# A change to a kernel

A Trainium2 kernel in raw Bass. Each change is traced through the code before it is run; then its result is given, and at the end why.

## The inputs

From the reference program:

~~~python
D_MODEL = 2048
BATCH = 1
SEQ = 256
DEPTH = 1
DEC_BATCH = 8
DEC_SEQ = 8
PAST_LEN = 1024
PAGE_SIZE = 128
N_HEADS = 16
HEAD_DIM = 64
KV_HEADS = 4
NSA_WIDTH = N_HEADS * HEAD_DIM
KV_WIDTH = KV_HEADS * HEAD_DIM
ROT_DIM = HEAD_DIM // 4
ROPE_THETA = 500000.0
L_CMP = 32
STRIDE = 16
CMP_R = L_CMP // STRIDE
CMP_HIDDEN = 128
L_SEL = 64
SEL_RATIO = L_SEL // STRIDE
SEL_INNER = (L_SEL - L_CMP) // STRIDE + 1
TOP_N = 16
WINDOW = 512
WIN_QB = 128
SEL_QB = 32
SGU_WIDTH = D_MODEL // 2
SGU_GROUPS = 8
SGU_GROUP_DIM = SGU_WIDTH // SGU_GROUPS
CHUNK = 128
MIX_WIDTH = NSA_WIDTH + SGU_WIDTH
IN_COLS = NSA_WIDTH + 6 * KV_WIDTH + 3 * N_HEADS + 2 * SGU_WIDTH
N_MEM = 256
MEM_HEADS = 4
MEM_HEAD_DIM = 128
MEM_WIDTH = MEM_HEADS * MEM_HEAD_DIM
N_GROUPS = 4
EXPERTS_PER_GROUP = 4
N_EXPERTS = N_GROUPS * EXPERTS_PER_GROUP
TOP_K_IN_GROUP = 2
EXPERT_FF = 512
EPS = 1e-6
NEG_INF = -1e30
BIG = 1e9
kernel_name = 'nsa_gmlp_hybrid_step'
~~~

The reference program's inputs, by name, type and shape:

~~~text
x_prompt: float32 [1, 256, 2048]
x_sample: float32 [8, 8, 2048]
cache_cmp_k: float32 [1, 80, 128, 4, 64]
cache_cmp_v: float32 [1, 80, 128, 4, 64]
cache_sel_k: float32 [1, 80, 128, 4, 64]
cache_sel_v: float32 [1, 80, 128, 4, 64]
cache_win_k: float32 [1, 8, 512, 4, 64]
cache_win_v: float32 [1, 8, 512, 4, 64]
cache_mem_k: float32 [1, 8, 256, 4, 128]
cache_mem_v: float32 [1, 8, 256, 4, 128]
page_table: int32 [8, 8]
mem_prompt: float32 [1, 256, 2048]
w_in: float32 [1, 2048, 4656]
g_attn_norm: float32 [1, 2048]
pe_cmp_k: float32 [1, 32, 64]
w_cmp_k1: float32 [1, 2048, 128]
w_cmp_k2: float32 [1, 128, 64]
pe_cmp_v: float32 [1, 32, 64]
w_cmp_v1: float32 [1, 2048, 128]
w_cmp_v2: float32 [1, 128, 64]
g_sgu_v: float32 [1, 1024]
w_sgu: float32 [1, 8, 128, 128]
b_sgu: float32 [1, 8, 128]
g_nsa_out: float32 [1, 1024]
g_sgu_out: float32 [1, 1024]
w_out: float32 [1, 2048, 2048]
g_mem_norm: float32 [1, 2048]
g_mem_src: float32 [1, 2048]
w_mem_q: float32 [1, 2048, 512]
w_mem_k: float32 [1, 2048, 512]
w_mem_v: float32 [1, 2048, 512]
w_mem_o: float32 [1, 512, 2048]
g_moe_norm: float32 [1, 2048]
w_router_group: float32 [1, 2048, 4]
w_router_expert: float32 [1, 2048, 16]
w_exp_gate: float32 [1, 16, 2048, 512]
w_exp_up: float32 [1, 16, 2048, 512]
w_exp_down: float32 [1, 16, 512, 2048]
g_final: float32 [2048]
~~~

## The kernel

This version passes the check below. Parts that the changes do not touch are left out, as marked.

~~~python
from contextlib import ExitStack, contextmanager
import concourse.bass as bass
import numpy as np
from concourse import mybir
F32 = mybir.dt.float32
I32 = mybir.dt.int32
ALU = mybir.AluOpType
ACT = mybir.ActivationFunctionType
AX = mybir.AxisListType.X
D = 2048
P = 128
KC = D // P
# ... lines 13 to 15 left out
NS = NB * NT
# ... lines 17 to 36 left out
IN_COLS = 4656
NMEM = 256
MH = 4
# ... lines 40 to 107 left out
def trunk(nc, A, out, scratch, const_at):
    top = ExitStack()
    with top:
# ... lines 111 to 122 left out
        bank = [bank2[i // 2][:, 512 * (i % 2):512 * (i % 2) + 512] for i in range(8)]
# ... lines 124 to 143 left out
            def _(sp):
                sp.dma_start(const[:, :], A["const"]).then_inc(const_loaded, 16)
                for dst, src in ((gain_attn, "g_attn_norm"), (gain_src, "g_mem_src"), (gain_mem, "g_mem_norm"),
                                 (gain_moe, "g_moe_norm")):
                    sp.dma_start(dst[:, :], A[src][0].rearrange("(p c) -> p c", c=KC)).then_inc(const_loaded, 16)
                sp.dma_start(gain_mix[0:64, :], A["g_nsa_out"][0].rearrange("(p c) -> p c", c=KC)).then_inc(const_loaded, 16)
                sp.dma_start(gain_mix[64:128, :], A["g_sgu_out"][0].rearrange("(p c) -> p c", c=KC)).then_inc(const_loaded, 16)
                sp.wait_ge(const_loaded, 16 * 7)
        def norm_transpose(tag, tiles, segs, stores=(), ahead=(), last=()):
            n, ns, width = len(tiles), len(segs), segs[0][1] - segs[0][0]
# ... lines 154 to 156 left out
            with ExitStack() as scope:
                hn = sb(scope, tag + "_hn", [P, 2, D])
                junk = hn[:, 1, 0:width]
# ... lines 160 to 162 left out
                def _(act):
                    for i, (src, _, _, loaded) in enumerate(tiles):
                        if loaded:
                            act.wait_ge(*loaded)
                        for j, (a, b) in enumerate(segs):
                            k = i * ns + j
                            if k:
                                act.wait_ge(squared, k)
                            act.activation(junk, src[:, a:b], ACT.Square,
                                           accum_out=ms[:, k:k + 1]).then_inc(squared, 1)
                    act.wait_ge(scaled, 1)
                    act.activation(ms[:, :], ms[:, :], ACT.Sqrt).then_inc(rooted, 1)
                @block.vector
                def _(dve):
                    own = dve_steps.on(dve)
                    dve.wait_ge(squared, n * ns)
                    dve.tensor_scalar(ms[:, :], ms[:, :], 1.0 / width, EPS, ALU.mult, ALU.add).then_inc(scaled, 1)
# ... lines 180 to 203 left out
                def _(pe):
                    for i in range(n):
                        pe.wait_ge(normed, ns * (i + 1))
                        if i >= 2:
                            pe.wait_ge(drained, 4 * (i - 1))
                        for c in range(KC):
                            mm = pe.transpose(bank[(i % 2) * 4 + c // 4][:, (c % 4) * P:(c % 4) * P + P],
                                              hn[:, i % 2, c:D:KC], ident)
                            if c % 4 == 3:
                                mm.then_inc(turned, 1)
                if stores or ahead or last:
                    @block.sync
                    def _(sp):
                        for dst, src, loaded in ahead:
                            sp.dma_start(dst, src).then_inc(loaded, 16)
                        for i, (dst, rows) in enumerate(stores):
                            sp.wait_ge(normed, ns * (i + 1))
                            sp.dma_start(dst, hn[0:rows, i % 2, :]).then_inc(stored[i % 2], 16)
                        for v in range(2):
                            if stores:
                                sp.wait_ge(stored[v], 16 * ((len(stores) + 1 - v) // 2))
                        for dst, src, loaded in last:
                            sp.dma_start(dst, src).then_inc(loaded, 16)
        def transpose_jobs(tag, jobs, loads=(), after=None):
            turned = [sem(tag + f"_turned{v}") for v in range(2)]
            copied = [sem(tag + f"_copied{v}") for v in range(2)]
            loaded = sem(tag + "_loaded")
            with nc.Block() as block:
                @block.sync
                def _(sp):
                    for dst, src in loads:
                        sp.dma_start(dst, src).then_inc(loaded, 16)
                @block.tensor
                def _(pe):
                    if loads:
                        pe.wait_ge(loaded, 16 * len(loads))
                    if after:
                        pe.wait_ge(*after)
                    for n, (blocks, _) in enumerate(jobs):
                        b = n % 4
                        if n >= 4:
                            pe.wait_ge(copied[n % 2], n // 2 - 1)
                        for rows, cols, off, src in blocks:
                            mm = pe.transpose(bank[b][0:cols, off:off + rows], src, ident[0:rows, 0:rows])
                        mm.then_inc(turned[n % 2], 1)
                def copies(eng, copy, v):
                    for n, (_, pairs) in enumerate(jobs):
                        if n % 2 != v:
                            continue
                        eng.wait_ge(turned[v], n // 2 + 1)
                        for dst, view in pairs:
                            ins = copy(dst, view(bank[n % 4]))
                        ins.then_inc(copied[v], 1)
                @block.scalar
                def _(act):
                    copies(act, act.copy, 0)
                @block.vector
                def _(dve):
                    copies(dve, dve.tensor_copy, 1)
        def project(tag, hT, toks, plan, wbuf, residual=False, chunks=KC, aside=None, first=None, x_loaded=None):
            loaded = [first if first and u == 0 else sem(tag + f"_w_loaded{u}") for u in range(2)]
            ready = [sem(tag + f"_ready{u}") for u in range(2)]
            copied = [sem(tag + f"_copied{u}") for u in range(2)]
            pairs, tile_of, peeled = plan
            def tiles(eng, body):
                if pairs:
                    with eng.Fori(0, pairs) as i:
                        for u in range(2):
                            body(u, i, *tile_of(i, u))
                for n, tile in enumerate(peeled):
                    body(n % 2, pairs + n // 2, *tile)
            with nc.Block() as block:
                @block.sync
                def _(sp):
                    def load(u, i, w, width, dst):
                        sp.wait_ge(ready[u], i * toks)
                        sp.dma_start(wbuf[u][:, 0:chunks, 0:width], w).then_inc(loaded[u], 16)
                    if not first:
                        tiles(sp, load)
                        return
                    if pairs:
                        w, width, _ = tile_of(0, 1)
                        sp.dma_start(wbuf[1][:, 0:chunks, 0:width], w).then_inc(loaded[1], 16)
                        with sp.Fori(1, pairs) as i:
                            for u in range(2):
                                load(u, i, *tile_of(i, u))
                    for n, tile in enumerate(peeled):
                        if pairs or n:
                            load(n % 2, pairs + n // 2, *tile)
                @block.tensor
                def _(pe):
                    def multiply(u, i, w, width, dst):
                        pe.wait_ge(loaded[u], i * 16 + 16)
# ... lines 297 to 304 stand in the diff
                def _(act):
                    if residual:
                        return
                    if aside:
                        act.wait_ge(ready[0], 1)
                        aside(act)
# ... lines 311 to 317 stand in the diff
                    if x_loaded:
                        dve.wait_ge(*x_loaded)
# ... lines 320 to 327 stand in the diff
        w_view = lambda name: A[name][0].rearrange("(p c) n -> p c n", c=KC)
        with ExitStack() as scope:
            hmT = sb(scope, "hmT", [P, KC, NMEM])
            wbuf = [sb(scope, f"w_mem{u}", [P, KC, 512]) for u in range(2)]
            mem_w_loaded = sem("mem_w_loaded")
            with ExitStack() as inner:
                mem_x = sb(inner, "mem_x", [P, 2, D])
                mem_loaded = sem("mem_loaded")
                with nc.Block() as block:
                    @block.sync
                    def _(sp):
                        sp.dma_start(mem_x[:, :, :], A["mem_prompt"][0].rearrange("(r p) n -> p r n", p=P)).then_inc(mem_loaded, 16)
                norm_transpose("mem_src", [(mem_x[:, r, :], gain_src, hmT[:, :, r * P:(r + 1) * P], (mem_loaded, 16))
                                           for r in range(2)], [(0, D)], ahead=[(wbuf[0][:, :, :], w_view("w_mem_k"), mem_w_loaded)])
            project("mem_kv", hmT, 2, (0, None, [
                (w_view("w_mem_k"), 512, lambda r: mem_kv[:, r, 0:512]),
                (w_view("w_mem_v"), 512, lambda r: mem_kv[:, r, 512:1024])]), wbuf, first=mem_w_loaded)
        attn = top.enter_context(ExitStack())
        Z = sb(attn, "Z", [P, TILES, IN_COLS])
        with ExitStack() as scope:
            hT = sb(scope, "hT", [P, KC, TILES * P])
            wbuf = [sb(scope, "w_in0", [P, KC, 512])]
            w_in = w_view("w_in")
            w_in_loaded = sem("w_in_loaded")
            with ExitStack() as inner:
                x0 = sb(inner, "x0", [P, TILES, D])
                x_loaded = sem("x_loaded")
                with nc.Block() as block:
                    @block.sync
                    def _(sp):
                        sp.dma_start(x0[0:NS, 2, :], A["x_sample"].rearrange("b t n -> (b t) n")).then_inc(x_loaded, 16)
                        for r in range(2):
                            sp.dma_start(x0[:, r, :], A["x_prompt"][0, r * P:(r + 1) * P, :]).then_inc(x_loaded, 16)
# ... lines 361 to 366 stand in the diff
            wbuf.append(sb(scope, "w_in1", [P, KC, 512]))
            def shift_windows(act):
                for cache, dst in (("cache_win_k", "win_k_s"), ("cache_win_v", "win_v_s")):
                    act.dma_start(out[dst][0, :, 0:WIN - NT].rearrange("b (s t) g d -> b s (t g d)", s=NT),
                                  A[cache][0, :, NT:WIN].rearrange("b (s t) g d -> b s (t g d)", s=NT)).then_inc(window_out, 16)
            project("w_in", hT, TILES, (4, lambda i, u: (w_in[:, :, bass.ds(i * 1024 + u * 512, 512)], 512,
                                                       lambda r: Z[:, r, bass.ds(i * 1024 + u * 512, 512)]), [
                (w_in[:, :, 4096:4608], 512, lambda r: Z[:, r, 4096:4608]),
                (w_in[:, :, 4608:IN_COLS], 48, lambda r: Z[:, r, 4608:IN_COLS])]), wbuf, aside=shift_windows, first=w_in_loaded)
        qT = sb(attn, "qT", [P, 8, TILES * P])
        qrT = sb(attn, "qrT", [P, 8, TILES * P])
        kT = sb(attn, "kT", [P, 4, TILES * P])
        state_out = sem("state_out")
        with ExitStack() as scope:
            QQ = sb(scope, "QQ", [P, TILES, 1024])
            QR = sb(scope, "QR", [P, TILES, 1024])
            vgain = sb(scope, "vgain", [P, SW])
            with ExitStack() as inner:
                ta = sb(inner, "rope_a", [P, 256])
                tb = sb(inner, "rope_b", [P, 256])
                vjunk = sb(inner, "vjunk", [P, SW])
                vms = sb(inner, "vms", [P, TILES])
                q_copied, v_squared, v_scaled, v_rooted = (sem(x) for x in ("q_copied", "v_squared", "v_scaled", "v_rooted"))
                roped, gated, v_ready, vgain_loaded = (sem(x) for x in ("roped", "gated", "v_ready", "vgain_loaded"))
                block = inner.enter_context(nc.Block())
                @block.scalar
                def _(act):
                    own = act_steps.on(act)
                    for r in range(TILES):
                        for c in range(2):
                            a = C_Q + 512 * c
                            for dst in (QR, QQ):
                                act.copy(dst[:, r, 512 * c:512 * c + 512].rearrange("p (j g d) -> p g j d", j=NJ, g=2),
                                         Z[:, r, a:a + 512].rearrange("p (g j d) -> p g j d", j=NJ, g=2)).then_inc(q_copied, 1)
                    own.link(act.activation(Z[:, :, C_U:IN_COLS], Z[:, :, C_U:IN_COLS], ACT.Gelu_apprx_tanh))
                    for r in range(TILES):
                        if r:
                            act.wait_ge(v_squared, r)
                        act.activation(vjunk[:, :], Z[:, r, C_V:C_V + SW], ACT.Square,
                                       accum_out=vms[:, r:r + 1]).then_inc(v_squared, 1)
                    act.activation(Z[:, :, C_G:C_G + 48], Z[:, :, C_G:C_G + 48], ACT.Sigmoid).then_inc(gated, 1)
                    act.wait_ge(v_scaled, 1)
                    act.activation(vms[:, :], vms[:, :], ACT.Sqrt).then_inc(v_rooted, 1)
                @block.vector
                def _(dve):
                    own = dve_steps.on(dve)
                    cos2 = cst("cos2", to="p (r n) -> p r n", r=TILES)
                    sin2 = cst("sin2", to="p (r n) -> p r n", r=TILES)
                    def rope(x, r, n, like):
                        def over(v):
                            while len(v.shape) < len(x.shape):
                                v = v.unsqueeze(1)
                            return v.to_broadcast(list(x.shape[:-1]) + [v.shape[-1]])
                        a, b = like(ta[:, 0:n * ROT]), like(tb[:, 0:n * ROT])
                        dve.tensor_tensor(a, x, over(cos2[:, r, :]), ALU.mult)
                        ix = tuple([slice(None)] * (len(x.shape) - 1))
                        dve.tensor_tensor(b[ix + (slice(0, 8),)], x[ix + (slice(8, 16),)], over(sin2[:, r, 0:8]), ALU.mult)
                        own.link(dve.tensor_tensor(b[ix + (slice(8, 16),)], x[ix + (slice(0, 8),)], over(sin2[:, r, 8:16]), ALU.mult))
                        own.link(dve.tensor_tensor(x, a, b, ALU.add))
                    dve.wait_ge(q_copied, 4 * TILES)
                    for r in range(TILES):
                        rope(QR[:, r, :].rearrange("p (h d) -> p h d", d=HD)[:, :, 0:ROT], r, NH,
                             lambda v: v.rearrange("p (h d) -> p h d", d=ROT))
                        rope(Z[:, r, C_KS:C_KS + 1024].rearrange("p (k h d) -> p k h d", k=2, d=HD)[:, :, 0:NG, 0:ROT], r, 2 * NG,
# ... lines 431 to 433 left out
                    dve.tensor_scalar(vms[:, :], vms[:, :], 1.0 / SW, EPS, ALU.mult, ALU.add).then_inc(v_scaled, 1)
# ... lines 435 to 437 left out
                    for r in range(TILES):
                        v = Z[:, r, C_V:C_V + SW]
# ... lines 440 to 442 left out
                def _(sp):
# ... lines 444 to 448 left out
                    def state(kind, col):
                        for r in range(2):
                            store(out[kind + "_p"][0, 0, r * P:(r + 1) * P].rearrange("r g d -> r (g d)"),
                                         Z[:, r, col:col + KVW])
                    def state_s(kind, col):
                        store(out[kind + "_s"][0].rearrange("b t g d -> (b t) (g d)"),
                                     Z[0:NS, 2, col:col + KVW])
# ... lines 456 to 467 left out
                    for kind, col in (("win_k_s", C_KW), ("win_v_s", C_VW)):
                        for b in range(NB):
                            store(out[kind][0, b, WIN - NT:WIN].rearrange("t g d -> t (g d)"),
                                         Z[b * NT:(b + 1) * NT, 2, col:col + KVW])
                    sp.wait_ge(gated, 1)
                    store(scratch["gates"], Z[0:NS, 2, C_G:C_G + 48])
                    sp.wait_ge(v_ready, TILES)
                    store(out["sgu_v_s"][0].rearrange("b t n -> (b t) n"), Z[0:NS, 2, C_V:C_V + SW])
# ... lines 476 to 479 left out
            for r in range(TILES):
# ... lines 481 to 485 left out
                jobs.append(([(P, P, n * P, Z[:, r, col:col + P]) for n, col in enumerate((C_KS, C_KS + P, C_KW, C_KW + P))],
# ... lines 487 to 498 left out
        with ExitStack() as scope:
# ... lines 500 to 526 left out
            with nc.Block() as block:
# ... lines 528 to 607 left out
                def regroup(eng, copy, v, turn):
# ... lines 609 to 611 left out
                    copy(rawg[0:n, v, :].rearrange("p (g s d) -> p g s d", g=NG, d=HD),
                         raw[0:n, v, :].rearrange("p (s g d) -> p g s d", g=NG, d=HD)).then_inc(regrouped[v], 1)
                def copy_blocks(eng, copy, v, turn, u):
                    wide = 4 * (NSUBP if is_prompt(turn) else P)
                    for k in range(4):
                        q = 2 * k + v
                        eng.wait_ge(sub_turned[v][k // 2], turn * 2 + k % 2 + 1)
                        copy(subT[:, u, q, 0:wide], bank[q % 4][:, 0:wide]).then_inc(sub_copied[v], 1)
                @block.scalar
                def _(act):
                    def step(turn, u, i, left):
                        if left > 0:
                            copy_blocks(act, act.copy, 0, turn + 1, 1 - u)
                        if left > 1:
                            regroup(act, act.copy, 0, turn + 2)
                        cols = NG * NCP if is_prompt(turn) else 2 * NG * NCS
                        act.wait_ge(hid_summed, turn + 1)
                        act.wait_ge(kv_made, turn)
                        act.activation(hid[:, 0:cols], bank[4][:, 0:cols], ACT.Silu, bias=pe_bias[:, u:u + 1]).then_inc(hid_ready, 1)
                    act.wait_ge(pe_ready, 1)
                    regroup(act, act.copy, 0, 0)
                    copy_blocks(act, act.copy, 0, 0, 0)
                    regroup(act, act.copy, 0, 1)
                    turns(act, step)
# ... lines 636 to 671 left out
        with ExitStack() as scope:
# ... lines 673 to 680 left out
            with nc.Block() as block:
                @block.sync
                def _(sp):
                    for h in range(NH):
                        sp.dma_start(gates_ht[h * NT:(h + 1) * NT, :, :],
                                     scratch["gates"][:, 3 * h:3 * h + 3].rearrange("(b t) c -> t b c", b=NB)).then_inc(gates_loaded, 16)
                @block.vector
                def _(dve):
# ... lines 689 to 709 left out
                    own.link(dve.tensor_tensor(ps[:, 0], inner[:, :, :, 0], inner[:, :, :, 1], ALU.add))
                    own.link(dve.tensor_tensor(ps[:, 1], ps[:, 0], inner[:, :, :, 2], ALU.add))
# ... lines 712 to 724 left out
                def _(act):
                    act.wait_ge(cmp_centred, 1)
                    act.activation(pc[:, :, :], sc[:, :, :], ACT.Exp).then_inc(cmp_exp, 1)
                @block.tensor
                def _(pe):
                    pe.wait_ge(bd_ready, 8)
                    for b in range(NB):
                        for c in range(2):
                            mm = pe.matmul(bank[0][:, NCS * b:NCS * b + NCS], q_bd[:, c, b, :], kcT[:, c, NCS * b:NCS * b + NCS],
                                           start=(c == 0), stop=(c == 1))
                    mm.then_inc(cmp_scored, 1)
                    pe.wait_ge(cmp_prob, 1)
                    pe.matmul(bank[1][:, 0:NB * NCS], cst("group"), pc[:, :, :].rearrange("p b n -> p (b n)"),
                              start=True, stop=True).then_inc(cmp_grouped, 1)
                    pe.wait_ge(cmp_gated, 1)
                    for b in range(NB):
                        mm = pe.transpose(bank[2 + b // 4][0:NCS, (b % 4) * P:(b % 4) * P + P], sc[:, b, :], ident)
                    mm.then_inc(cmp_turned, 1)
        with ExitStack() as scope:
# ... lines 744 to 767 left out
            with nc.Block() as block:
                @block.sync
                def _(sp):
                    def load(b, u, i, left):
                        ids = [sp.value_load(pages[0:1, bass.ds(b * NPG + j, 1)], min_val=0, max_val=A["cache_sel_k"].shape[1] - 1)
                               for j in range(NPG)]
                        for kind in "kv":
                            if kind == "k":
                                sp.wait_ge(k_turned[1], b * 3)
                                to, done = k_in[:, :, :], k_loaded
                            else:
                                sp.wait_ge(o_made[u], i)
                                to, done = v_in[:, u, :, :], v_loaded[u]
                            for j in range(NPG):
                                sp.dma_start(to[:, j, :], A["cache_sel_" + kind][0, bass.ds(ids[j], 1)].rearrange("o p g d -> (o p) (g d)")).then_inc(done, 16)
                            sp.dma_start(to[:, NPG:12, :], A["cache_win_" + kind][0, bass.ds(b, 1)].rearrange("o (n p) g d -> p (o n) (g d)", p=P)).then_inc(done, 16)
                    samples(sp, load)
# ... lines 785 to 789 left out
                def _(pe):
# ... lines 791 to 816 left out
                    def step(b, u, i, left):
                        if left:
                            scores(b + 1)
                        for n, blocks in enumerate(PBLOCKS):
# ... lines 821 to 824 left out
                            for k, (slot, off, width) in enumerate(blocks):
                                mm = pe.transpose(bank[6 + n % 2][0:width, k * P:k * P + P], s[:, u, off:off + width], ident)
# ... lines 827 to 833 left out
                        for c in range(2):
                            cols = slice(c * P, c * P + P)
                            terms = [(v_in[:, u, n, cols], pT[:, n, :]) for n in range(8)] \
                                + [(Z[0:NS, 2, C_VS + c * P:C_VS + c * P + P], pT[0:NS, 8, :])] \
                                + [(v_in[:, u, 8 + n, cols], pT[:, 9 + n, :]) for n in range(4)] \
                                + [(Z[0:NS, 2, C_VW + c * P:C_VW + c * P + P], pT[0:NS, 13, :])] \
# ... lines 840 to 847 left out
                def copy_keys(eng, copy, v, b):
                    for n, (c, m) in enumerate(KBLOCKS):
                        if n % 2 == v:
                            eng.wait_ge(k_turned[v], b * 3 + n // 2 + 1)
                            copy(keyT[:, c, 512 * m:512 * m + 512], bank[4 + v]).then_inc(k_copied[v], 1)
                BRANCHES = ((0, S_W), (S_W, S_W + WIN + NS))
                @block.scalar
                def _(act):
# ... lines 856 to 860 left out
                    def values(b):
                        act.copy(vc_now[:, :], vc[:, bass.ds(b, 1), :].rearrange("p o n -> p (o n)")).then_inc(vc_ready, 1)
                    copy_keys(act, act.copy, 0, 0)
                    values(0)
                    copy_keys(act, act.copy, 0, 1)
                    exps(0, 0)
                    def step(b, u, i, left):
                        for n, blocks in enumerate(PBLOCKS):
# ... lines 869 to 871 left out
                            for k in part:
                                act.copy(pT[0:NS, blocks[k][0], :], bank[6 + n % 2][0:NS, k * P:k * P + P])
                            a, z, slot = full[0], full[-1] + 1, blocks[full[0]][0]
                            act.copy(pT[:, slot:slot + z - a, :], bank[6 + n % 2][:, a * P:z * P].rearrange("p (k r) -> p k r", r=P)).then_inc(p_copied, 1)
# ... lines 876 to 879 left out
                        if left > 1:
                            copy_keys(act, act.copy, 0, b + 2)
                    samples(act, step)
                @block.vector
                def _(dve):
# ... lines 885 to 888 left out
                    def take(b, u):
# ... lines 890 to 892 left out
                        for a, width, src, mask in (
# ... lines 894 to 897 left out
                            dst = s[:, u, a:a + width]
                            if a == 0:
                                dst = dst.rearrange("p (k l) -> p k l", l=LSEL)
                            ins = dve.scalar_tensor_tensor(out=dst, in0=src, scalar=SCALE, in1=mask, op0=ALU.mult, op1=ALU.add)
# ... lines 902 to 942 left out
        with ExitStack() as scope:
# ... lines 944 to 950 left out
            turned, copied = sem("p_turned"), sem("p_copied")
# ... lines 952 to 960 left out
            with nc.Block() as block:
                @block.tensor
                def _(pe):
                    def scores(n):
                        r, g, kind = STEPS[n]
                        c, half = g // 2, slice(64 * (g % 2), 64 * (g % 2) + 64)
# ... lines 967 to 969 left out
                        if kind == 0:
                            if n >= 2:
                                pe.wait_ge(o_taken, n - 1)
                            for j in range(NJ):
                                pe.matmul(bank[4][:, NCP * j:NCP * j + NCP], qT[half, 4 * c + j, rows], kcT_p[half, c, :],
                                          start=True, stop=True)
                        for j in range(NJ):
                            mm = pe.matmul(bank2[kind][:, SEQ * j:SEQ * j + keys], qrT[half, 4 * c + j, rows],
                                           kT[half, 2 * kind + c, 0:keys], start=True, stop=True)
                        mm.then_inc(scored, 1)
                    def finish(n):
# ... lines 981 to 984 left out
                        for m, blocks in enumerate(blocks_of(r, kind)):
                            k = BEFORE[n] + m
                            if k >= 2:
                                pe.wait_ge(copied, k - 1)
                            for y, (_, src, width) in enumerate(blocks):
                                mm = pe.transpose(bank[6 + k % 2][0:width, y * P:y * P + P], src, ident)
                            mm.then_inc(turned, 1)
                        pe.wait_ge(copied, BEFORE[n + 1])
# ... lines 993 to 995 left out
                        for j in range(NJ):
                            for kt in range(r + 1):
                                mm = pe.matmul(bank[5][:, (kind * NJ + j) * HD:(kind * NJ + j) * HD + HD], pT[:, slot(r, kind, j, kt), :],
                                               Z[:, kt, col + HD * g:col + HD * g + HD], start=(kt == 0), stop=(kt == r))
# ... lines 1000 to 1010 left out
                def _(act):
# ... lines 1012 to 1021 left out
                    for n, (r, g, kind) in enumerate(STEPS):
                        for m, blocks in enumerate(blocks_of(r, kind)):
                            act.wait_ge(turned, BEFORE[n] + m + 1)
                            w, first = blocks[0][2], blocks[0][0]
                            act.copy(pT[0:w, first:first + len(blocks), :],
                                     bank[6 + (BEFORE[n] + m) % 2][0:w, 0:len(blocks) * P].rearrange("p (k r) -> p k r", r=P)).then_inc(copied, 1)
# ... lines 1028 to 1030 left out
                def _(pool):
                    for n, (r, g, kind) in enumerate(STEPS):
                        if kind == 0:
                            c_mul = cst("cmp_mul", to="p (r k) -> p r k", r=2)[:, r, :].unsqueeze(1).to_broadcast([P, NJ, NCP])
                            pool.wait_ge(exp_c_ready, n // 2 + 1)
                            pool.tensor_tensor(s_c[:, :, :], s_c[:, :, :], c_mul, ALU.mult).then_inc(c_ready, 1)
                @block.vector
                def _(dve):
                    own = dve_steps.on(dve)
                    def take(n):
# ... lines 1041 to 1044 left out
                        if kind == 0:
                            c_add = cst("cmp_add", to="p (r k) -> p r k", r=2)[:, r, :].unsqueeze(1).to_broadcast([P, NJ, NCP])
                            dve.scalar_tensor_tensor(out=s_c[:, :, :], in0=bank[4][:, 0:NJ * NCP].rearrange("p (j k) -> p j k", j=NJ),
                                                     scalar=SCALE, in1=c_add, op0=ALU.mult, op1=ALU.add)
                        dve.scalar_tensor_tensor(out=s[:, kind, :, 0:keys], in0=bank2[kind][:, :].rearrange("p (j k) -> p j k", j=NJ)[:, :, 0:keys],
                                                 scalar=SCALE, in1=causal, op0=ALU.mult, op1=ALU.add).then_inc(s_taken, 1)
# ... lines 1051 to 1056 left out
                    def weigh(n):
# ... lines 1058 to 1066 left out
                        gate = Z[:, r, C_G + 12 * g:C_G + 12 * g + 12].rearrange("p (j c) -> p c j", c=3)
# ... lines 1068 to 1077 left out
                        if kind == 0:
                            own.link(dve.tensor_tensor(o_part[:, 0, :], o_part[:, 0, :], o_part[:, 2, :], ALU.add))
                        else:
                            own.link(dve.tensor_tensor(mix[:, r, 256 * g:256 * g + 256], o_part[:, 0, :], o_part[:, 1, :], ALU.add))
# ... lines 1082 to 1086 left out
        with ExitStack() as scope:
# ... lines 1088 to 1104 left out
            with nc.Block() as block:
                @block.gpsimd
                def _(pool):
                    pool.memset(mix[NS:P, 2, :], 0.0)
                @block.vector
                def _(dve):
# ... lines 1111 to 1118 left out
                    for r in range(TILES):
                        rows = P if r < 2 else NS
                        dve.wait_ge(mixed, r + 1)
                        for g in range(SG):
                            bias = bT[:, g:g + 1] if r < 2 else rep[:, SG * NT + g:SG * NT + g + 1]
                            b = (0, 2, 5)[r] + g // 4
                            dve.scalar_tensor_tensor(out=mix[0:rows, r, SW + P * g:SW + P * g + P], in0=bank[b][0:rows, P * (g % 4):P * (g % 4) + P],
                                                     scalar=bias, in1=Z[0:rows, r, C_U + P * g:C_U + P * g + P], op0=ALU.add, op1=ALU.mult)
                @block.tensor
                def _(pe):
# ... lines 1129 to 1133 left out
                    for r in range(TILES):
# ... lines 1135 to 1137 left out
                        for g in range(SG):
                            b = (0, 2, 5)[r] + g // 4
                            lhsT = wsT[:, g, :] if r < 2 else bd[:, g].rearrange("p b t -> p (b t)")
                            mm = pe.matmul(bank[b][0:rows, P * (g % 4):P * (g % 4) + P], lhsT,
                                           Z[0:rows, r, C_V + P * g:C_V + P * g + P], start=True, stop=True)
# ... lines 1143 to 1149 left out
        wbuf = [sb(w_out_scope, f"w_out{u}", [P, KC, 512]) for u in range(2)]
        with nc.Block() as block:
            @block.sync
            def _(sp):
                sp.dma_start(x[0:NS, 2, :], A["x_sample"].rearrange("b t n -> (b t) n")).then_inc(x_again, 16)
                sp.dma_start(x[:, 0:2, :], A["x_prompt"][0].rearrange("(r p) n -> p r n", p=P)).then_inc(x_again, 16)
                sp.dma_start(wbuf[0][:, :, :], w_view("w_out")[:, :, 0:512]).then_inc(w_out_loaded, 16)
            @block.vector
            def _(dve):
                dve.memset(x[NS:P, 2, :], 0.0)
        norm_transpose("mix", [(mix[:, r, :], gain_mix, mixT[:, :, r * P:(r + 1) * P], None) for r in range(TILES)],
                       [(0, SW), (SW, D)])
        with ExitStack() as scope:
            w_out = w_view("w_out")
            project("w_out", mixT, TILES, (2, lambda i, u: (w_out[:, :, bass.ds(i * 1024 + u * 512, 512)], 512,
                                                          lambda r: x[:, r, bass.ds(i * 1024 + u * 512, 512)]), []), wbuf, residual=True, first=w_out_loaded, x_loaded=(x_again, 32))
        w_out_scope.close()
        mix_scope.close()
        with ExitStack() as era:
            o_mT = sb(era, "o_mT", [P, MH, TILES * P])
            with ExitStack() as scope:
# ... lines 1171 to 1175 left out
                with ExitStack() as inner:
                    hT = sb(inner, "hT_mem", [P, KC, TILES * P])
                    w_q = sb(inner, "w_q", [P, KC, MW])
                    wq_loaded, hq_made = sem("wq_loaded"), sem("hq_made")
                    norm_transpose("mem", [(x[:, r, :], gain_mem, hT[:, :, r * P:(r + 1) * P], None) for r in range(TILES)], [(0, D)],
# ... lines 1181 to 1183 left out
                    with nc.Block() as block:
                        @block.tensor
                        def _(pe):
                            pe.wait_ge(wq_loaded, 16)
                            for h in range(MH):
                                for c in range(KC):
                                    mm = pe.matmul(bank[h][:, 0:TILES * P], w_q[:, c, h * MD:(h + 1) * MD], hT[:, c, :],
                                                   start=(c == 0), stop=(c == KC - 1))
                                mm.then_inc(hq_made, 1)
                        @block.vector
                        def _(dve):
                            for h in range(MH):
                                dve.wait_ge(hq_made, h + 1)
                                dve.tensor_copy(hqT[:, h, :], bank[h][:, 0:TILES * P])
# ... lines 1198 to 1211 left out
                copied = [sem(f"m_copied{v}") for v in range(2)]
# ... lines 1213 to 1217 left out
                with nc.Block() as block:
                    @block.tensor
                    def _(pe):
                        pe.wait_ge(m_v_loaded, 16 * NB)
                        for n in range(4):
# ... lines 1223 to 1234 left out
                            for m, blocks in enumerate(BLOCKS[n]):
                                k = M_BEFORE[n] + m
                                if k >= 2:
                                    pe.wait_ge(copied[k % 2], k // 2)
# ... lines 1239 to 1241 left out
                            for v in range(2):
                                pe.wait_ge(copied[v], half_up(M_BEFORE[n + 1], v))
# ... lines 1244 to 1257 left out
                    def copy_blocks(eng, copy, v, n):
                        for m, blocks in enumerate(BLOCKS[n]):
                            k = M_BEFORE[n] + m
                            if k % 2 == v:
                                eng.wait_ge(turned[v], k // 2 + 1)
                                copy(pT[:, blocks[0][0]:blocks[-1][0] + 1, :],
                                     bank[2 + v][:, 0:len(blocks) * P].rearrange("p (k r) -> p k r", r=P)).then_inc(copied[v], 1)
                    @block.scalar
                    def _(act):
                        for n in range(4):
                            act.wait_ge(max_ready, n + 1)
                            for j in range(PARTS[n]):
                                act.activation(s[:, j, :], s[:, j, :], ACT.Exp, bias=stat[:, 0, j:j + 1],
                                               accum_out=stat[:, 1, j:j + 1]).then_inc(exp_ready, 1)
                            copy_blocks(act, act.copy, 0, n)
# ... lines 1273 to 1302 left out
            with ExitStack() as scope:
                wbuf = [sb(scope, f"w_o{u}", [P, MH, 512]) for u in range(2)]
                w_o = A["w_mem_o"][0].rearrange("(c p) n -> p c n", p=P)
                project("w_mem_o", o_mT, TILES, (2, lambda i, u: (w_o[:, :, bass.ds(i * 1024 + u * 512, 512)], 512,
                                                                lambda r: x[:, r, bass.ds(i * 1024 + u * 512, 512)]), []), wbuf,
                        residual=True, chunks=MH)
# ... lines 1309 to 1323 left out
        with ExitStack() as scope:
            w_r = sb(scope, "w_r", [P, KC, 20])
            wr_loaded = sem("r_wr_loaded")
            hT = sb(scope, "hT_moe", [P, KC, TILES * P])
            norm_transpose("moe", [(x[:, r, :], gain_moe, hT[:, :, r * P:(r + 1) * P], None) for r in range(TILES)], [(0, D)],
# ... lines 1329 to 1348 left out
            with nc.Block() as block:
                @block.tensor
                def _(pe):
                    pe.wait_ge(wr_loaded, 32)
                    for r in range(TILES):
                        for c in range(KC):
                            mm = pe.matmul(bank[0][:, 20 * r:20 * r + 20], hT[:, c, r * P:(r + 1) * P], w_r[:, c, :],
                                           start=(c == 0), stop=(c == KC - 1))
                    mm.then_inc(logits_made, 1)
                    pe.wait_ge(sel_ready, 1)
                    for r in range(TILES):
                        for q in range(r):
                            pe.matmul(bank[1][:, NE * r:NE * r + NE], cst("ones"), sel[:, 2, q, :], start=(q == 0), stop=False)
                        pe.matmul(bank[1][:, NE * r:NE * r + NE], cst("tri_strict"), sel[:, 2, r, :], start=(r == 0), stop=True)
                    for q in range(TILES):
                        mm = pe.matmul(bank[1][:, 3 * NE:4 * NE], cst("ones"), sel[:, 2, q, :], start=(q == 0), stop=(q == TILES - 1))
                    mm.then_inc(rank_made, 1)
                @block.scalar
                def _(act):
                    act.wait_ge(g_centred, 1)
                    act.activation(eg[:, :, :], eg[:, :, :], ACT.Exp).then_inc(g_exp, 1)
                    act.wait_ge(e_centred, 1)
                    act.activation(m[:, 5, :], m[:, 4, :], ACT.Exp).then_inc(e_exp, 1)
                @block.vector
                def _(dve):
# ... lines 1374 to 1378 left out
                    dve.tensor_scalar(blank[:, :, 2:3].rearrange("p n o -> p (n o)").bitcast(I32),
                                      cst("token")[:, 0:1].to_broadcast([P, 49]), float(2 * TILES * P), None, ALU.add).then_inc(blank_ready, 1)
# ... lines 1381 to 1401 left out
                    L(dve.scalar_tensor_tensor(out=fl[:, 1], in0=oh[:, 1], scalar=NEG, in1=fl[:, 0], op0=ALU.mult, op1=ALU.add))
# ... lines 1403 to 1410 left out
                    L(dve.tensor_tensor(sel[:, 2], sel[:, 0], sel[:, 1], ALU.add))
                    dve.tensor_tensor(sel[:, 2], sel[:, 2], wide(cst("valid"), NE), ALU.mult).then_inc(sel_ready, 1)
                    dve.wait_ge(e_exp, 1)
                    L(dve.tensor_scalar(m[:, 6, :], m[:, 5, :], 1.0, None, ALU.add))
# ... lines 1415 to 1419 left out
                    for k in range(2):
# ... lines 1421 to 1424 left out
                        L(dve.tensor_tensor(pos[:, 1, :], pos[:, 1, :], pos[:, 0, :], ALU.add))
                        for n in range(1, TILES):
                            L(dve.tensor_scalar(pos[:, 2, :], pos[:, 0, :], n * P - 0.5, float((NE - 1) * P), ALU.is_gt, ALU.mult))
                            L(dve.tensor_tensor(pos[:, 1, :], pos[:, 1, :], pos[:, 2, :], ALU.add))
                        dve.tensor_copy(pos_i[:, k, :], pos[:, 1, :])
                        dve.tensor_copy(row[:, :, k, 0].bitcast(I32), cst("token"))
                        L(dve.tensor_scalar(row[:, :, k, 2].bitcast(I32), cst("token"), float(k * TILES * P), None, ALU.add))
# ... lines 1432 to 1436 left out
                    L(dve.tensor_tensor(cnt[:, 1:2], cnt[:, 1:2], cnt[:, 2:3], ALU.add))
                    L(dve.tensor_scalar(pairs[0:1, 0:1], cnt[0:1, 1:2], NE / 2.0, NE / 2.0, ALU.mult, ALU.add))
                @block.gpsimd
                def _(pool):
                    pool.wait_ge(blank_ready, 1)
                    pool.dma_start(scratch["slots"].rearrange("(n p) c -> p n c", p=P), blank[:, :, :]).then_inc(blanked, 16)
                    pool.wait_ge(blanked, 16)
                    pool.wait_ge(rows_ready, 1)
                    for k in range(2):
                        for r in range(TILES):
                            rows = P if r < 2 else NS
                            pool.indirect_dma_start(out=scratch["slots"], out_offset=bass.IndirectOffsetOnAxis(ap=pos_i[0:rows, k, r:r + 1], axis=0),
                                                    in_=row[0:rows, r, k, :], in_offset=None).then_inc(slotted, 16)
                    pool.wait_ge(slotted, 16 * 2 * TILES)
        with ExitStack() as scope:
            slot = sb(scope, "slot", [P, 2, 4])
            rows_in = sb(scope, "rows_in", [P, 2, D])
            hT = sb(scope, "hT_e", [P, 2, KC, P])
# ... lines 1455 to 1468 left out
            with nc.Block() as block:
                @block.sync
                def _(sp):
                    n = sp.value_load(pairs[0:1, 0:1], min_val=NE // 2, max_val=TILES * NE // 2)
                    with sp.Fori(1, n * 2) as turn:
                        for used, loads in expert_loads(turn % NE):
                            sp.wait_ge(used, turn)
                            for dst, src, loaded in loads:
                                sp.dma_start(dst, src).then_inc(loaded, 16)
# ... lines 1478 to 1498 left out
                def _(pe):
# ... lines 1500 to 1508 left out
                    def step(turn, u, i):
                        pe.wait_ge(h_copied, turn * 4 + 4)
                        for q in range(4):
                            pe.wait_ge(gu_loaded[q], turn * 32 + 32)
                            for c in range(4 * q, 4 * q + 4):
                                pe.matmul(bank[4], hT[:, u, c, :], w_g[:, c, :], start=(c == 0), stop=(c == KC - 1))
                                mm = pe.matmul(bank[5], hT[:, u, c, :], w_u[:, c, :], start=(c == 0), stop=(c == KC - 1))
# ... lines 1516 to 1532 left out
                def _(act):
                    def step(turn, u, i):
                        act.wait_ge(gu_used[3], turn + 1)
                        act.wait_ge(act_ready, turn)
                        act.activation(gate[:, :], bank[4], ACT.Silu).then_inc(silu_ready, 1)
                        act.wait_ge(a_turned, turn + 1)
                        act.copy(actT[:, :, :], bank[6].rearrange("p (k r) -> p k r", k=4)).then_inc(a_copied, 1)
                        act.wait_ge(d_used[3], turn + 1)
                        act.wait_ge(y_stored, turn * 16)
                        for n in range(2):
                            act.copy(y[:, 512 * n:512 * n + 512], bank[n]).then_inc(y_copied_a, 1)
                    turns(act, step)
                @block.vector
                def _(dve):
                    def drain(turn, u):
                        for q in range(4):
                            dve.wait_ge(h_turned, turn * 4 + q + 1)
                            dve.tensor_tensor(hT[:, u, 4 * q:4 * q + 4, :], bank[6 + q % 2].rearrange("p (c r) -> p c r", c=4),
# ... lines 1551 to 1562 left out
        with ExitStack() as scope:
# ... lines 1564 to 1570 left out
            with nc.Block() as block:
# ... lines 1572 to 1588 left out
                def _(dve):
                    own = dve_steps.on(dve)
                    def add(r):
                        rows = P if r < 2 else NS
                        dve.wait_ge(y_loaded[r], 32)
                        own.link(dve.tensor_tensor(x[0:rows, r, :], x[0:rows, r, :], y2[0:rows, 0, r, :], ALU.add))
                        dve.tensor_tensor(x[0:rows, r, :], x[0:rows, r, :], y2[0:rows, 1, r, :], ALU.add).then_inc(summed, 1)
# ... lines 1596 to 1602 left out
                    for r in range(TILES + 1):
                        if r < TILES:
                            add(r)
                        if r >= 1:
                            finish(r - 1)
                        if r < TILES:
                            dve.wait_ge(squared, r + 1)
                            dve.tensor_scalar(ms[:, r:r + 1], ms[:, r:r + 1], 1.0 / D, EPS, ALU.mult, ALU.add).then_inc(scaled, 1)
                @block.scalar
                def _(act):
                    for r in range(TILES):
                        act.wait_ge(summed, r + 1)
                        if r:
                            act.wait_ge(squared, r)
                        act.activation(junk[:, :], x[:, r, :], ACT.Square, accum_out=ms[:, r:r + 1]).then_inc(squared, 1)
                        act.wait_ge(scaled, r + 1)
                        act.activation(ms[:, r:r + 1], ms[:, r:r + 1], ACT.Sqrt).then_inc(rooted, 1)
# ... lines 1620 to 1642 left out
~~~

## The check

Each version is built for the chip and then run in the instruction-level simulator with its race detector on. The run must end, and the outputs must be finite and agree with the reference within bounds. A version can fail by a data race, a semaphore race, a deadlock, NaN or inf, wrong values, a read of memory that it has not written, or a refusal by the build. The simulator fills memory that was never written with NaN and refuses most reads of bytes that still belong to an earlier tile.

## Change 1, to the kernel above

~~~diff
--- before.py
+++ after.py
@@ -297,8 +297,13 @@
                         pe.wait_ge(copied[u], i * toks)
                         for r in range(toks):
                             for c in range(chunks):
-                                mm = pe.matmul(bank[4 * u + r][:, 0:width], hT[:, c, r * P:(r + 1) * P],
-                                               wbuf[u][:, c, 0:width], start=(c == 0), stop=(c == chunks - 1))
+                                if r < 2:
+                                    mm = pe.matmul(bank[4 * u + r][:, 0:width], hT[:, c, r * P:(r + 1) * P],
+                                                   wbuf[u][:, c, 0:width], start=(c == 0), stop=(c == chunks - 1))
+                                    continue
+                                for h in range(2):
+                                    mm = pe.matmul(bank[4 * u + r][64 * h:64 * h + 64, 0:width // 2], hT[:, c, r * P:r * P + NS],
+                                                   wbuf[u][:, c, h * (width // 2):(h + 1) * (width // 2)], start=(c == 0), stop=(c == chunks - 1))
                             mm.then_inc(ready[u], 1)
                     tiles(pe, multiply)
                 @block.scalar
@@ -311,7 +316,12 @@
                     def take(u, i, w, width, dst):
                         for r in range(0, toks, 2):
                             act.wait_ge(ready[u], i * toks + r + 1)
-                            act.copy(dst(r), bank[4 * u + r][:, 0:width]).then_inc(copied[u], 1)
+                            if r < 2:
+                                act.copy(dst(r), bank[4 * u + r][:, 0:width]).then_inc(copied[u], 1)
+                                continue
+                            half = width // 2
+                            act.copy(dst(r)[0:NS, 0:half], bank[4 * u + r][0:NS, 0:half])
+                            act.copy(dst(r)[0:NS, half:width], bank[4 * u + r][64:128, 0:half]).then_inc(copied[u], 1)
                     tiles(act, take)
                 @block.vector
                 def _(dve):
@@ -320,8 +330,13 @@
                     def take(u, i, w, width, dst):
                         for r in range(0, toks) if residual else range(1, toks, 2):
                             dve.wait_ge(ready[u], i * toks + r + 1)
+                            if residual and r < 2:
+                                dve.tensor_tensor(dst(r), bank[4 * u + r][:, 0:width], dst(r), ALU.add).then_inc(copied[u], 1)
+                                continue
                             if residual:
-                                dve.tensor_tensor(dst(r), bank[4 * u + r][:, 0:width], dst(r), ALU.add).then_inc(copied[u], 1)
+                                half = width // 2
+                                dve.tensor_tensor(dst(r)[0:NS, 0:half], bank[4 * u + r][0:NS, 0:half], dst(r)[0:NS, 0:half], ALU.add)
+                                dve.tensor_tensor(dst(r)[0:NS, half:width], bank[4 * u + r][64:128, 0:half], dst(r)[0:NS, half:width], ALU.add).then_inc(copied[u], 1)
                                 continue
                             dve.tensor_copy(dst(r), bank[4 * u + r][:, 0:width]).then_inc(copied[u], 1)
                     tiles(dve, take)
@@ -361,6 +376,9 @@
                     @block.vector
                     def _(dve):
                         dve.memset(x0[NS:P, 2, :], 0.0)
+                    @block.gpsimd
+                    def _(pool):
+                        pool.memset(Z[NS:P, 2, :], 0.0)
                 norm_transpose("attn", [(x0[:, r, :], gain_attn, hT[:, :, r * P:(r + 1) * P], (x_loaded, 48))
                                         for r in range(TILES)], [(0, D)],
                                ahead=[(wbuf[0][:, :, :], w_in[:, :, 0:512], w_in_loaded)])
~~~

### Trace

1. The diff, hunk by hunk.
- Hunk 1 (PE `multiply`): for r = 2, each chunk issues two matmuls into `bank[4*u+2][64h:64h+64, 0:width//2]`. The stationary operand is `hT[:, c, 256:256+NS]` and the moving operand is half h of `wbuf[u]`. `ready[u]` rides on the last `mm`.
- Hunk 2 (ACT `take`): for r = 2, two copies go into `dst(2)[0:NS, ...]`, from PSUM partitions 0:NS and 64:128. `copied[u]` is on the second.
- Hunk 3 (DVE `take`, residual): for r = 2, two `tensor_tensor` adds, each PSUM plus `x` into `x[0:NS]`. `copied[u]` is on the second.
- Hunk 4: a GpSimd `memset(Z[NS:P, 2, :], 0.0)` is added in the block that loads `x0`.

2. Sizes. NS = NB·NT = 8·8 = 64, and TILES = 3.
- "mem_kv" has toks = 2, so r is 0 or 1 and it runs the old path.
- "w_in" (copy path), "w_out" and "w_mem_o" (residual path, chunks 16 and 4) reach r = 2, which uses bank 2 for u = 0 and bank 6 for u = 1.
- Widths are 512 (half 256) and 48 (half 24).

3. Matmul shapes. The stationary operand is [128, 64], the moving one is [128, 256] or [128, 24], and the output is [64, 256] or [64, 24]. The Trainium skill, "TensorE: Matmul & The Clock Gate", says the column tile follows from the output's start partition, at 0/32/64/96. Starts 0 and 64 are legal. Both operands start at partition 0, so both writes belong to the same row tile. Token columns 256..319 of `hT` hold the sample rows, in "w_in" and "w_out" written by the unchanged `norm_transpose`.

4. Do the two interleaved groups spoil each other's written-bits? The issue order in bank 2 is (c0,h0,start), (c0,h1,start), (c1,h0), (c1,h1), …, (c15,h1,stop). The second start arrives while group h0 is open. The Trainium skill, "PSUM — Partial Sum Buffer", says a start clears the bits of the bank only on the quadrants the matmul writes, and that groups in different quadrants of one bank are independent. Group h0 writes quadrants 0 and 1, and h1 writes quadrants 2 and 3. The start of h1 leaves the bits of h0 set, so (c1,h0) adds. Its warning about two row tiles writing one bank does not apply, by step 3. Both sums come out complete.

5. Is `ready[u]` sound on the last `mm` only? After the loops `mm` is (c = chunks−1, h = 1). Matmuls complete in program order on PE, so h0's last matmul has finished by then. There is still one increment per r, so three per tile.
- "w_in", u = 0, i = 0: ACT waits for 1 (r = 0) and 3 (r = 2), and DVE waits for 2.
- i = 2: waits are 7, 9 and 8.
- Peeled tiles, i = 4: waits are 13, 15 and 14.

SP's `wait_ge(ready[u], i * toks)` before reloading `wbuf[u]` still follows the last read of that buffer.

6. Does `copied[u]` still cover bank reuse? In "w_in", ACT gives two increments per tile and DVE one, totalling 3. PE waits `copied[u] >= i*3`: 0, 3, 6, 9, 12. No increment of tile i can come before PE passes that wait, so the count is met only by all three. In the residual path DVE gives three per tile.

The new first copy (columns 0:half) has no increment of its own. It sits ahead of the incrementing copy on the ScalarE or VectorE queue, both strict FIFO. The passing kernel's untracked `act.copy(pT[0:NS, ...])` has the same form, but what closes the point here is the in-order queue. The first instruction's PSUM read precedes the one that signals.

7. Neighbours on the same engine. The ACT pair writes `Z[0:64, 2, a:a+256]` and `Z[0:64, 2, a+256:a+512]`, which are disjoint, and neither reads what the other writes. The DVE pair updates `x[0:64, 2, a:a+256]` and `x[0:64, 2, a+256:a+512]` in place, also disjoint, so there is no same-engine read-after-write. With `a = i*1024 + u*512`, successive tiles are disjoint too. While ACT reads bank 2, DVE reads bank 1 and PE writes banks 4 to 6. PE returns to bank 2 only after the `copied[0]` wait.

8. Values. PSUM [0:64, 0:half] holds token t times weight columns 0:half. PSUM [64:128, 0:half] holds token t times columns half:width, at partition 64+t. The second copy moves it to partition t, columns half:width, which is the correct place. For the last tile, `Z[0:64, 2, 4608:4632]` and `[4632:4656]` end at IN_COLS = 4656. Only PSUM bytes just written are read.

9. Operand legality of the partition shift.
- The ACT copy reads PSUM from partition 64 and writes SBUF from partition 0, 64 partitions each, both quadrant-aligned. The Trainium skill does not say whether the build accepts that on ScalarE.
- The DVE add has one PSUM input (start 64) and one SBUF input (start 0). The Trainium skill, "VectorE: DVE Perf Modes", says the back end compares the start partitions of SBUF inputs and refuses differing ones, and that the hang needs two SBUF tensor inputs. Only one input here is SBUF, so neither condition is met, and the limit of one PSUM input holds. Its hold model tracks start quadrants separately per memory, which admits such mixed starts.
- Inside `Fori`, `dst(r)` is a slice with register offset `bass.ds(...)`, and it is now sliced again with `[0:NS, half:width]`. How the builder composes that is not printed, so the point stays open.

10. Who writes `Z[64:128, 2, :]` now? Previously the full-tile copy wrote zeros there, the product of the zeroed `x0` rows. Now the GpSimd memset writes the same zeros over all 4656 columns, in SBUF, from partition 64. `Z` is allocated just above the block, after the "mem_kv" scope has closed, and `hT`, `wbuf` and `x0` are separate live tensors.

The first readers are the q copies `Z[:, r, a:a+512]` and the Gelu over `Z[:, :, C_U:IN_COLS]`, several blocks later. No semaphore is attached to the memset, so the order rests on block ends. The unchanged `dve.memset(x0[NS:P, 2, :], 0.0)` in the same block is read by ACT in the next block after only an `x_loaded` wait. `pool.memset(mix[NS:P, 2, :], 0.0)` is likewise unsignalled. The check passing with the first shows that a block end orders engine writes, GpSimd likely included. The projection writes only rows 0:64 of tile 2, so it never overlaps the memset.

11. Padding rows of `x`. `x[64:128, 2, :]` is zeroed by `dve.memset(x[NS:P, 2, :], 0.0)` and the residual adds now skip it, so it stays 0. The norms give 0·1/sqrt(EPS) = 0, which is finite. Routing masks those rows with `cst("valid")`, and the scatter and final adds use `0:NS` rows, so no printed output depends on them.

12. Stale PSUM. Columns half:512 of banks 2 and 6 are no longer written by the r = 2 matmuls. The printed later users write with start or by transpose before they read. Some readers are left out. No new tensor is allocated, so space is unchanged.

13. Weighing. No step produced a fault that is certain. The counts are unchanged, the values land correctly, and the padding is supplied by hunk 4. The riskiest new access is the interleaved pair of starts in banks 2 and 6. It is closed by the output slice `[64 * h:64 * h + 64, 0:width // 2]`, which keeps the groups in separate quadrants. Possible failures remain, in the order they would be met:
- a build refusal of the partition-shifted operands or of the re-sliced register-offset destination (step 9);
- a race report on the unsignalled first copy (step 6).

The version is expected to pass.

Verdict before the run: it passes the check (chance of passing: 77 in 100).

### Result

The version passed the check. It also gave the right result on a Trainium2 chip.

## Why change 1 passed

A near version read memory that it had not written, or went out of bounds:

~~~text
RuntimeError: Attempt to read data for sbuf tensor Z (id: 20) accessed memory that's potentially conflicting with
  - w_mem0 (line 112, 
~~~

From that version to this one:

~~~diff
--- before.py
+++ after.py
@@ -377,4 +377,7 @@
                     def _(dve):
                         dve.memset(x0[NS:P, 2, :], 0.0)
+                    @block.gpsimd
+                    def _(pool):
+                        pool.memset(Z[NS:P, 2, :], 0.0)
                 norm_transpose("attn", [(x0[:, r, :], gain_attn, hT[:, :, r * P:(r + 1) * P], (x_loaded, 48))
                                         for r in range(TILES)], [(0, D)],
~~~

The change narrows every write by which `project` evacuates tile 2 to the sample rows. ACT now copies into `dst(r)[0:NS, 0:half]` and `dst(r)[0:NS, half:width]`, where the old `act.copy(dst(r), ...)` filled all 128 partitions. In "w_in" that leaves `Z[64:128, 2, :]` with no writer in the projection, while later readers still take every partition: the q copies of `Z[:, r, a:a + 512]` for r = 2, and the Gelu over `Z[:, :, C_U:IN_COLS]`.

`pool.memset(Z[NS:P, 2, :], 0.0)` supplies those bytes under the name `Z`. The near version lacks only that block. Its message reports a read of `Z` conflicting with `w_mem0`, one of the two weight buffers of the closed "mem_kv" scope, whose space `Z` evidently took over. The rule is the check's: most reads of bytes that still belong to an earlier tile are refused. The message, as far as it is printed, names no instruction; the first reader is likely the q copy for r = 2. In the original kernel the full-tile copy protected those reads.

The second risk was two starts interleaved in banks 2 and 6. The slice `[64 * h:64 * h + 64, 0:width // 2]` puts the groups in quadrants 0–1 and 2–3. The Trainium skill, "PSUM — Partial Sum Buffer", states that groups in different quadrants of one bank are independent.

The trace in hindsight. Step 10 decided it: it asked who writes `Z[64:128, 2, :]` and found the memset. Step 13 ranked the interleaved starts as riskiest, but the near version shows the padding rows of `Z` were the real fault line.

The result settles both doubts of step 9 (partition-shifted operands, re-sliced `bass.ds` destination): the build accepted them and the chip run was right. The unsignalled first copy of step 6 drew no race report. Step 10's block-end ordering was inferred from other unsignalled memsets rather than a printed line. Step 2's NS and TILES, and steps 11 and 12, rested partly on left-out lines.

To carry over. When a change narrows an evacuation copy to fewer partitions of a tile, list the later reads that still span all 128 partitions. Confirm that some instruction writes the dropped rows under that tensor's name before the first such read.
